# Forward pass mixing sliding-window attention, mLSTM, MLP, MoBA/stick-breaking and PEER

A Trainium2 kernel in Tile, and a series of changes to it. Each change is traced through the code, then its result is given.

The residual stream X stays in SBUF as eight blocks of 128 features by 256 tokens, and the operands of every dense weight product are split into high and low F32R parts that TensorE combines with three matmuls. `Weights` streams the weights through three raw buffers on the sync queue, while ScalarE and VectorE split them into five-deep `whi` and `wlo` halves. Eight PSUM banks are shared by the tags mm (3), ac (4) and sd (1), and the evacuation of each `prod_t` and `prod_m` product is deferred through `pending` until `flush()`. Attention heads, mLSTM heads and routing run as Python generators in three lanes, which `tick()` advances between matmuls so that their instructions interleave with the dense products. Tile derives the semaphores and slot waits, and the code's emitted order under `tc.manual_schedule()` decides what stands in front of what.

## The inputs

The reference program's inputs, by name, type and shape:

~~~text
x: float32 [1, 256, 1024]
norm_mix_g: float32 [2, 1024]
w_in: float32 [2, 1024, 6664]
conv_w: float32 [2, 4, 1024]
conv_b: float32 [2, 1024]
b_igate: float32 [2, 4]
b_fgate: float32 [2, 4]
mlstm_norm_g: float32 [2, 1024]
attn_sinks: float32 [2, 16]
rel_bias: float32 [32, 16]
w_branch_m: float32 [2, 1024, 1024]
w_branch_a: float32 [2, 1024, 1024]
w_out: float32 [2, 1024, 1024]
norm_mlp_g: float32 [2, 1024]
w_up: float32 [2, 1024, 4096]
w_down: float32 [2, 4096, 1024]
final_norm_g: float32 [1024]
norm1_g_2: float32 [1, 1024]
w_in_2: float32 [1, 1024, 5120]
w_out_moba_2: float32 [1, 512, 1024]
w_out_sb_2: float32 [1, 512, 1024]
w_mix_out_2: float32 [1, 1024, 1024]
norm2_g_2: float32 [1, 1024]
peer_w_q_2: float32 [1, 1024, 2048]
peer_sub_keys_2: float32 [1, 8, 2, 128, 128]
peer_u_2: float32 [1, 16384, 1024]
peer_v_2: float32 [1, 16384, 1024]
final_norm_g_2: float32 [1024]
~~~

## The kernel

This version passes the check below. Parts that the changes do not touch are left out, as marked.

~~~python
import math
from collections import deque
import numpy as np
import concourse.bass as bass
import concourse.tile as tile
from concourse import mybir
F32 = mybir.dt.float32
F32R = mybir.dt.float32r
BF16 = mybir.dt.bfloat16
U32 = mybir.dt.uint32
AF = mybir.ActivationFunctionType
OP = mybir.AluOpType
PSUM = bass.MemoryType.PSUM
D = 1024
T = 256
KT = 8
EPS = 1e-6
NEG = -1e30
LOOK = 3
NA = 56
NB = 84
PK_G = 0
PK_CW = 56
PK_CB = PK_CW + 64
PK_BG = PK_CB + 16
PK_SK = PK_BG + 4
PK_WG = PK_SK + 32
PK_N = PK_WG + 320
C_ID = 0
C_IO = 128
C_TRI = 256
C_CM = 384
C_ZM = 640
C_OH = 1024
C_ON = 1408
C_N = 1792
Q_HEADS = [(j, 4 + j) if j < 4 else (4 + j, 8 + j) for j in range(8)]
# ... lines 38 to 93 left out
    def tk(w, j):
        k = w.shape[0] // 128
        n = 16 // k
        b = w[:, j * n * 128:(j + 1) * n * 128].reshape(k, 128, n, 128)
        return b.transpose(1, 2, 0, 3).reshape(128, 2048)
    def mk(w, c0, nc, k0):
        nk = 2048 // nc
        b = w[k0 * 128:(k0 + nk) * 128, c0:c0 + nc].reshape(nk, 128, nc)
        return b.transpose(1, 0, 2).reshape(128, 2048)
# ... lines 103 to 144 left out
    def colv(a):
        return a.reshape(-1, 128).T
# ... lines 147 to 194 left out
class Weights:
    def __init__(self, nc, pool, wst, order):
        self.nc, self.pool, self.wst, self.order = nc, pool, wst, order
        self.raw, self.halves = {}, {}
        self.loaded = self.split = self.used = 0
    def load(self):
        if self.loaded < len(self.order):
            t = self.pool.tile([128, 2048], F32, name="raw", tag="raw", bufs=3)
            self.nc.sync.dma_start(t, self.wst[self.loaded])
            self.raw[self.loaded] = t
            self.loaded += 1
    def pump(self, upto):
        nc = self.nc
        while self.split < min(upto, 2 * len(self.order)):
            p, h = divmod(self.split, 2)
            while self.loaded <= p:
                self.load()
            src = self.raw[p][:, h * 1024:(h + 1) * 1024]
            hi = self.pool.tile([128, 1024], F32R, name="whi", tag="whi", bufs=LOOK + 2)
            lo = self.pool.tile([128, 1024], F32R, name="wlo", tag="wlo", bufs=LOOK + 2)
            nc.scalar.copy(hi, src)
            nc.vector.tensor_sub(lo, src, hi.bitcast(F32))
            self.halves[self.split] = (hi, lo)
            self.split += 1
# ... lines 219 to 221 left out
    def get(self, nm):
        assert self.order[self.used // 2][0] == nm, (self.order[self.used // 2], nm)
        self.pump(self.used + 1 + LOOK)
        r = self.halves.pop(self.used)
        self.used += 1
        return r
    def get_all(self, nm, n):
        self.pump(self.used + LOOK + 2)
        r = [self.halves.pop(self.used + i) for i in range(n)]
        self.used += n
        assert self.order[(self.used - 1) // 2][0] == nm
        return r
def body(tc, wst, xt, pk_d, cst_d, alibi_d, mg_d, fg_d, sk_d, rb_d, out, upto=99, dbg=None):
    nc = tc.nc
    dbg = dbg or {}
    def dump(name, ap):
        if name in dbg:
            nc.sync.dma_start(dbg[name], ap)
    with tc.tile_pool(name="main", bufs=1) as sp, tc.tile_pool(name="wk", bufs=1) as wk, \
            tc.tile_pool(name="ws", bufs=1) as wp, tc.tile_pool(name="ps", bufs=1, space=PSUM) as ps, \
            tc.tile_pool(name="dr", bufs=1, space=bass.MemoryType.DRAM) as dr, tc.manual_schedule():
        pools = {}
        def slot(tag, dt=F32, n=2048):
            return pools["at"].tile([128, n], dt, name=tag, tag=tag)
        ws = Weights(nc, wp, wst, plan())
        mm, act, dve = nc.tensor.matmul, nc.scalar.activation, nc.vector
        def bank(tag, n):
            return ps.tile([128, 512], F32, name=tag, tag=tag, bufs=n)
        def mmb():
            return bank("mm", 3)
        def acb():
            return bank("ac", 4)
        def sdb():
            return bank("sd", 1)
        def v3(t, a, b, off=0):
            return t[:, off:off + a * b].rearrange("p (a b) -> p a b", a=a)
        def cat(o, n):
            return pools["cst"][:, o - 256:o - 256 + n]
        def r8(tag):
            return v3(slot(tag, F32R), 8, T)
        X = sp.tile([128, 8, T], F32, name="X")
        for j in range(4):
            nc.sync.dma_start(X[:, 2 * j:2 * j + 2], xt[:, 512 * j:512 * j + 512].rearrange("p (a b) -> p a b", a=2))
        pk = wk.tile([128, PK_N], F32, name="pk")
        nc.scalar.dma_start(pk, pk_d)
        cst = wk.tile([128, 256], F32, name="cst")
        nc.scalar.dma_start(cst, cst_d[:, :256])
        ws.load()
        ws.load()
        ident = cst[:, C_ID:C_ID + 128]
        iota = cst[:, C_IO:C_IO + 128]
        ones = wk.tile([128, 256], F32, name="ones")
        dve.memset(ones, 1.0)
        epsc = wk.tile([128, 1], F32, name="epsc")
        dve.memset(epsc, EPS)
        lanes = [deque(), deque(), deque()]
        clock = [0, 0.0, 1.0]
        pending = []
        def advance(lane):
            while lane:
                try:
                    next(lane[0])
                    return
                except StopIteration:
                    lane.popleft()
        def tick():
            clock[1] += clock[2]
            while clock[1] >= 1:
                clock[1] -= 1
                clock[0] ^= 1
                advance(lanes[clock[0]])
            advance(lanes[2])
        def start(gens, rate):
            clock[2] = rate
            for i, g in enumerate(gens):
                lanes[i % 2].append(g)
            return gens
        def finish(gens):
            while any(g.gi_frame is not None for g in gens):
                for lane in lanes:
                    advance(lane)
        def drain(which=(0, 1, 2)):
            while any(lanes[i] for i in which):
                for i in which:
                    advance(lanes[i])
        def flush():
            while pending:
                pending.pop(0)()
        def three(out_ap, hi, lo, ah, al, first, last):
            mm(out_ap, hi, ah, start=first, stop=False, skip_group_check=True)
            mm(out_ap, hi, al, start=False, stop=False, skip_group_check=True)
            mm(out_ap, lo, ah, start=False, stop=last, skip_group_check=True)
        def prod_t(nm, act_parts, done, n, nk=KT, outer=False, k2=False, mid=None, keep=False):
            if k2:
                ah, al = [{k: t[:, k // 2, k % 2] for k in range(nk)} for t in act_parts]
            else:
                ah, al = [{k: t[:, k] for k in range(nk)} for t in act_parts]
            def step(p, b, w, k, o):
                s = slice(o * 128, o * 128 + 128)
                three(p[:, b * T:b * T + T], w[0][:, s], w[1][:, s], ah[k], al[k], k == 0 and b == 0, k == nk - 1)
            def first(k):
                if k == 1:
                    flush()
            for j in range(n):
                p = mmb()
                if nk == KT and outer and j == 0:
                    w = ws.get_all(nm, 2)
                    for k in range(nk):
                        for b in range(2):
                            step(p, b, w[b], k, k)
                        first(k)
                        if k % 2 and k < 7:
                            tick()
                elif nk == KT:
                    for b in range(2):
                        w = ws.get(nm)
                        for k in range(nk):
                            step(p, b, w, k, k)
                            first(k)
                            if k == 3 or (k == 7 and b == 0):
                                tick()
                else:
                    w = ws.get(nm)
                    for b in range(2):
                        for k in range(nk):
                            step(p, b, w, k, b * nk + k)
                            first(k)
                        if b == 0:
                            tick()
                if j == 0 and mid:
                    pending.append(mid)
                pending.append(lambda j=j, p=p: done(j, p))
                tick()
            if not keep:
                flush()
        def prod_m(nm, act_parts, done, n, nc_):
            ah, al = act_parts
            kh = 1024 // nc_
            for j in range(n):
                p = [mmb(), mmb()]
                for h in range(KT // kh):
                    hi, lo = ws.get(nm)
                    for t in range(2):
                        o = p[t][:, :nc_]
                        for kk in range(kh):
                            k = h * kh + kk
                            s = slice(kk * nc_, (kk + 1) * nc_)
                            a, b = ah[:, k, t * 128:t * 128 + 128], al[:, k, t * 128:t * 128 + 128]
                            mm(o, a, hi[:, s], start=k == 0, stop=False)
                            mm(o, a, lo[:, s], start=False, stop=False)
                            mm(o, b, hi[:, s], start=False, stop=k == KT - 1)
                        if h == 0 and t == 0:
                            flush()
                        if h < KT // kh - 1 or t == 0:
                            tick()
                pending.append(lambda j=j, p=p: done(j, p))
                tick()
            flush()
        def parts(hi, lo, src):
            nc.scalar.copy(hi, src)
            dve.tensor_sub(lo, src, hi.bitcast(F32))
        def b2(t):
            return t[:, None, :].to_broadcast([128, 2, T])
        H = [sp.tile([128, 8, T], F32R, name=n) for n in ("Hh", "Hl")]
        acc = wk.tile([128, 512], F32, name="acc")
        R = wk.tile([128, T + 2], F32, name="R")
        Rb, rt = R[:, :T], R[:, T:]
        Rb8 = wk.tile([128, T], F32, name="Rb8")
        gff = wk.tile([128, 8], F32, name="gff")
        def gain(i):
            return pk[:, PK_G + 8 * i:PK_G + 8 * i + 8]
        def sum_sq(j, a, g=None):
            sq = a if j == 0 else wk.tile([128, 512], F32, name="sq", bufs=2)
            if g is None:
                act(v3(sq, 2, T), X[:, 2 * j:2 * j + 2], AF.Square)
            else:
                for b in range(2):
                    act(sq[:, b * T:b * T + T], X[:, 2 * j + b], AF.Square, scale=g[:, 2 * j + b:2 * j + b + 1])
            if j:
                dve.tensor_add(a, a, sq)
        def norm_pair(j, g):
            for k in (2 * j, 2 * j + 1):
                act(H[0][:, k], X[:, k], AF.Identity, scale=g[:, k:k + 1])
            for k in (2 * j, 2 * j + 1):
                dve.scalar_tensor_tensor(H[1][:, k], X[:, k], g[:, k:k + 1], H[0][:, k].bitcast(F32),
                                         op0=OP.mult, op1=OP.subtract)
        def norm_sums(g2=None, acc2=None):
            for j in range(4):
                sum_sq(j, acc)
            if g2 is not None:
                for j in range(4):
                    sum_sq(j, acc2, g2)
        def token_sums(a):
            dve.tensor_add(a[:, :T], a[:, :T], a[:, T:])
            p = sdb()
            mm(p[:, :T], ones[:, :128], a[:, :T], start=True, stop=True)
            for t in range(2):
                mm(p[:, T + t:T + t + 1], a[:, t * 128:t * 128 + 128], ones[:, :1], start=True, stop=True,
                   skip_group_check=True)
            return p[:, :T + 2]
        def mean_r():
            s = wk.tile([128, T + 2], F32, name="std", bufs=1)
            act(s, token_sums(acc), AF.Sqrt, scale=1.0 / D, bias=epsc)
            dve.reciprocal(R, s)
            dve.tensor_scalar_mul(Rb8, Rb, 0.125)
        def mean_r2(acc2):
            mean_r()
            p = token_sums(acc2)
            s = wk.tile([128, T + 2], F32, name="std", bufs=1)
# ... lines 431 to 434 left out
            r1 = pools["at"].tile([128, T], F32, name="r1", tag="junk")
# ... lines 436 to 438 left out
            def rest():
                for k in range(KT):
                    dve.scalar_tensor_tensor(X[:, k], X[:, k], gain(6)[:, k:k + 1], r1, op0=OP.mult, op1=OP.mult)
                    if k % 2:
                        yield
            lanes[2].append(rest())
        BT = []
        def bias_table():
            BT.extend(v3(slot(f"BT{i}"), 8, T) for i in range(2))
            tmp = slot("MQ")
            rb = wk.tile([32, 16], F32, name="rb")
            nc.scalar.dma_start(rb, rb_d)
            oh = tmp[:, :768]
            nc.scalar.dma_start(oh, cst_d[:, C_OH:])
            p = sdb()
            mm(p[:16, :384], rb, oh[:32, :384], start=True, stop=True)
            row = tmp[:16, 768:1152]
            dve.tensor_add(row, p[:16, :384], oh[:16, 384:768])
            d = dr.tile([16, 128, 384], F32, name="toep")
            nc.gpsimd.dma_start(d, row[:, None, :].to_broadcast([16, 128, 384]))
            for i in range(2):
                src = bass.AP(tensor=d.tensor, offset=d.offset + 8 * i * 128 * 384 + 127,
                              ap=[[383, 128], [128 * 384, 8], [1, 256]])
                nc.gpsimd.dma_start(BT[i], src)
        O_ = {}
        def soft_head(j, e, Q, K, V, kblk, vcol, bias, sink, Y):
            at = pools["at"]
            sm = at.tile([128, 12], F32, name="sm", bufs=2)
            r = slice(64 * e, 64 * e + 64)
            p = acb()
            q, k = Q[r, j], K[r, kblk]
            mm(p[:, :128], q[:, :128], k[:, :128], start=True, stop=True)
            mm(p[:, 128:384], q[:, 128:], k, start=True, stop=True, skip_group_check=True)
            yield
            L = at.tile([128, 384], F32, name="L", bufs=2)
            ow = ((0, 128), (128, 256))
            for b, (o, w) in enumerate(ow):
                dve.tensor_tensor_reduce(L[:, o:o + w], p[:, o:o + w], bias[:, 256 - w:], 1.0,
                                         NEG if sink is None else sink, op0=OP.add, op1=OP.max,
                                         accum_out=sm[:, b:b + 1])
            dve.tensor_scalar_mul(sm[:, 2:4], sm[:, :2], -1.0)
            for b, (o, w) in enumerate(ow):
                act(L[:, o:o + w], L[:, o:o + w], AF.Exp, bias=sm[:, 2 + b:3 + b], accum_out=sm[:, 4 + b:5 + b])
            if sink is not None:
                act(sm[:, 6:8], sm[:, 2:4], AF.Exp, bias=sink)
            yield
            if sink is not None:
                dve.tensor_add(sm[:, 4:6], sm[:, 4:6], sm[:, 6:8])
            dve.reciprocal(sm[:, 8:10], sm[:, 4:6])
            p = acb()
            for i in range(3):
                nc.tensor.transpose(p[:, i * 128:i * 128 + 128], L[:, i * 128:i * 128 + 128], ident)
            P = at.tile([128, 384], F32, name="PT", bufs=2)
            nc.scalar.copy(P, p[:, :384])
            yield
            yield from values(j, e, P, V[:, :, vcol:vcol + 64], sm[:, 8:10], Y)
        def values(j, e, P, v, rden, Y):
            p = acb()
            mm(p[:, :64], P[:, :128], v[:, 0], start=True, stop=True, skip_group_check=True)
            mm(p[:, 64:128], P[:, 128:256], v[:, 0], start=False, stop=False, skip_group_check=True)
            mm(p[:, 64:128], P[:, 256:384], v[:, 1], start=False, stop=True, skip_group_check=True)
            both = j in O_
            O = O_.pop(j) if both else pools["at"].tile([128, 2, 128], F32, name="O", bufs=2)
            if not both:
                O_[j] = O
            o, p3 = O[:, :, 64 * e:64 * e + 64], v3(p, 2, 64)
            if rden is None:
                nc.scalar.copy(o, p3)
            else:
                dve.tensor_tensor(o, p3, rden[:, :, None].to_broadcast([128, 2, 64]), op=OP.mult)
            yield
            if both:
                p = acb()
                for b in range(2):
                    nc.tensor.transpose(p[:, b * 128:b * 128 + 128], O[:, b], ident)
                parts(Y[0][:, j], Y[1][:, j], p[:, :T])
                yield
        def stick_head(j, e, Q, K, V, Y):
            at = pools["at"]
            r = slice(64 * e, 64 * e + 64)
            q, k = Q[r, j], K[r, j]
            p = acb()
            mm(p[:, :T], k[:, :128], q, start=True, stop=True)
            mm(p[:, T:384], k[:, 128:], q[:, 128:], start=True, stop=True, skip_group_check=True)
            yield
            z = at.tile([128, 384], F32, name="L", bufs=2)
            s = at.tile([128, 384], F32, name="PT", bufs=2)
# ... lines 526 to 532 left out
            tri = cat(C_TRI, 128)
            p = acb()
            mm(p[:, :T], tri, s[:, :T], start=True, stop=False, skip_group_check=True)
            mm(p[:, 128:T], ones[:, :128], s[:, T:384], start=False, stop=True, skip_group_check=True)
# ... lines 537 to 543 left out
        def mixer(l):
            CV, MQt, MV, MOt = slot("CV", n=8 * 259), slot("MQ"), slot("MV", n=8 * 257), slot("MO")
            MQ, MO = v3(MQt, 8, T), v3(MOt, 2, 1024)
            AQ, KV = v3(slot("AQ"), 8, T), slot("KV")
            GBt = slot("GB")
            GB = v3(GBt, 8, T)
            HA = (r8("HA"), r8("HB"))
            AK, AV = v3(KV, 2, T), v3(KV, 2, 256, off=512)
# ... lines 552 to 556 left out
            wg = [pools["at"].tile([128, 160], F32R, name=n, tag="O", bufs=2) for n in ("wgh", "wgl")]
            parts(wg[0], wg[1], pk[:, PK_WG + 160 * l:PK_WG + 160 * l + 160])
            def ev_scaled(dst, r):
                def f(j, p):
                    dve.tensor_tensor(dst[:, 2 * j:2 * j + 2], v3(p, 2, T), b2(r), op=OP.mult)
                return f
            prod_t("aq", H, ev_scaled(AQ, Rb8), 4, outer=True, mid=mean_r)
            prod_t("ak", H, ev_scaled(AK, Rb), 1)
            def ev_av(j, p):
                for t in range(2):
                    act(AV[:, t], p[t][:, :256], AF.Copy, scale=rt[:, t:t + 1])
            prod_m("av", H, ev_av, 1, 256)
            G = acc[:4].rearrange("p (a b) -> p a b", a=2)
# ... lines 570 to 583 left out
            def ev_mqk(j, p):
                dve.tensor_tensor(CVx[:, 2 * j:2 * j + 2, 3:], v3(p, 2, T), b2(Rb), op=OP.mult)
# ... lines 586 to 602 left out
            def ev_mv(j, p):
                for t in range(2):
                    act(MV4[:, t, 2 * j:2 * j + 2, :256], v3(p[t], 2, 256), AF.Copy, scale=rt[:, t:t + 1])
            prod_m("mv", H, ev_mv, 2, 512)
            def ev_mo(j, p):
                for t in range(2):
                    act(MO[:, t, 512 * j:512 * j + 512], p[t], AF.Copy, scale=rt[:, t:t + 1])
            prod_m("mo", H, ev_mo, 2, 512)
            act(MOt, MOt, AF.Sigmoid)
            HM = []
            acol = wk.tile([128, 2, 4], F32, name="acol")
            expm = wk.tile([128, 2, 4], F32, name="expm")
            nM = pools["at"].tile([4, T], F32, name="nM")
            def gates():
                ig, F = G[:, 0], G[:, 1]
                ww = pools["at"].tile([128, 2, T], F32, name="ww", tag="hm", bufs=2)
# ... lines 619 to 643 left out
            def mlstm(h):
                if True:
# ... lines 646 to 651 left out
                    W = pools["at"].tile([128, 384], F32, name="L", bufs=2)
# ... lines 653 to 658 left out
                    P = pools["at"].tile([128, 384], F32, name="PT", bufs=2)
                    dve.scalar_tensor_tensor(P, kq[:, :384], 128 ** -0.5, W, op0=OP.mult, op1=OP.mult)
                    yield
                    N = [acb(), acb()]
# ... lines 663 to 665 left out
                    sm = wk.tile([128, 24], F32, name="sm", bufs=3)
                    junk = pools["at"].tile([128, 256], F32, name="junk")
# ... lines 668 to 680 left out
                    hm = pools["at"].tile([128, 2, 256], F32, name="hm", bufs=2)
# ... lines 682 to 695 left out
            def ev_ba(j, p):
                s = slice(2 * j, 2 * j + 2)
                dve.tensor_tensor(GB[:, s], v3(p, 2, T), GB[:, s], op=OP.mult)
            finish(swa)
            prod_t("ba", HA, ev_ba, 4)
            GAt = slot("HA")
            GA = v3(GAt, 8, T)
            prod_t("ga", H, ev_scaled(GA, Rb), 4)
            drain()
            act(GAt, GAt, AF.Sigmoid)
            Y = (r8("HB"), r8("KV"))
            prod_t("bm", HM, merge(GA, GB, Y), 4, k2=True)
            residual("wo", Y, gain(2 * l + 1))
        def merge(GA, GB, Y):
            def f(j, p):
                s = slice(2 * j, 2 * j + 2)
                dve.tensor_tensor(GA[:, s], v3(p, 2, T), GA[:, s], op=OP.mult)
                dve.tensor_add(GA[:, s], GA[:, s], GB[:, s])
                parts(Y[0][:, s], Y[1][:, s], GA[:, s])
            return f
        def residual(nm, Y, g):
            def ev(j, p):
                dve.tensor_add(X[:, 2 * j:2 * j + 2], v3(p, 2, T), X[:, 2 * j:2 * j + 2])
                norm_pair(j, g)
            prod_t(nm, Y, ev, 4, outer=True)
            norm_sums()
        def mlp(g, g2=None, acc2=None):
            U = (v3(slot("CV", F32R), 4, 512), v3(slot("MQ", F32R), 4, 512))
            RL = slot("MV")
            banks = [acb() for _ in range(4)]
            def ev_up(j, p):
                rl = RL[:, 512 * (j % 4):512 * (j % 4) + 512]
                sq = wk.tile([128, 512], F32, name="sq", bufs=2)
                dve.scalar_tensor_tensor(v3(rl, 2, T), v3(p, 2, T), 0.0, b2(Rb), op0=OP.max, op1=OP.mult)
                act(sq, rl, AF.Square)
                parts(U[0][:, j % 4], U[1][:, j % 4], sq)
            def down(kt, w, bs):
                hi, lo = w
                i, o = (kt // 2) % 4, (kt % 2) * T
                for b in bs:
                    if b == 1:
                        flush()
                    for c in (2 * b, 2 * b + 1):
                        s = slice(c * 128, c * 128 + 128)
                        three(banks[b][:, (c % 2) * T:(c % 2) * T + T], hi[:, s], lo[:, s],
                              U[0][:, i, o:o + T], U[1][:, i, o:o + T], kt == 0 and c % 2 == 0, kt == 31)
            for j in range(16):
                prod_t("up", H, lambda _, p, j=j: ev_up(j, p), 1, outer=j == 0, mid=None if j else mean_r,
                       keep=True)
                if 0 < j:
                    for h in range(2):
                        down(2 * j - 2 + h, ws.get("dn"), range(4))
            w = ws.get_all("dn", 2)
            for b in range(4):
                for i in range(2):
                    down(30 + i, w[i], [b])
                dve.tensor_add(X[:, 2 * b:2 * b + 2], v3(banks[b], 2, T), X[:, 2 * b:2 * b + 2])
                norm_pair(b, g)
            norm_sums(g2, acc2)
        def mixer2(acc2):
            ALI = v3(slot("BT0"), 8, T)
            nc.gpsimd.dma_start(ALI, alibi_d.rearrange("p (a b) -> p a b", a=8))
            qk = [slot("MV"), slot("MO")]
            QA, KA, QB, KB = [v3(qk[i // 2], 4, T, off=1024 * (i % 2)) for i in range(4)]
            vv = slot("KV")
            VA, VB = v3(vv, 2, 512), v3(vv, 2, 512, off=1024)
            GAt, GBt = slot("HA"), slot("GB")
            GA, GB = v3(GAt, 8, T), v3(GBt, 8, T)
            ya, yb = slot("AQ", F32R), slot("HB", F32R)
            YA = (v3(ya, 4, T), v3(ya, 4, T, off=1024))
            YB = (v3(yb, 4, T), v3(yb, 4, T, off=1024))
            Y = (r8("CV"), r8("MQ"))
            def ev(dst, r):
                def f(j, p):
                    dve.tensor_tensor(dst[:, 2 * j:2 * j + 2], v3(p, 2, T), b2(r), op=OP.mult)
                return f
            def ev_v(dst):
                def f(j, p):
                    for t in range(2):
                        act(dst[:, t], p[t], AF.Copy, scale=rt[:, t:t + 1])
                return f
            prod_t("qa", H, ev(QA, Rb8), 2, outer=True, mid=lambda: mean_r2(acc2))
            prod_t("ka", H, ev(KA, Rb), 2)
            prod_m("va", H, ev_v(VA), 1, 512)
            moba = start([soft_head(j, e, QA, KA, VA, j, 128 * j + 64 * e, ALI[:, 2 * j + e], None, YA)
                          for j in range(4) for e in range(2)], 1.5)
            prod_t("qb", H, ev(QB, Rb8), 2)
            prod_t("kb", H, ev(KB, Rb), 2)
            prod_m("vb", H, ev_v(VB), 1, 512)
            stick = start([stick_head(j, e, QB, KB, VB, YB) for j in range(4) for e in range(2)], 1.5)
            prod_t("g2a", H, ev(GA, Rb), 4)
            prod_t("g2b", H, ev(GB, Rb), 4)
            act(GAt, GAt, AF.Sigmoid)
            act(GBt, GBt, AF.Sigmoid)
            def ev_om(j, p):
                s = slice(2 * j, 2 * j + 2)
                dve.tensor_tensor(GA[:, s], v3(p, 2, T), GA[:, s], op=OP.mult)
            finish(moba)
            prod_t("om", YA, ev_om, 4, nk=4)
            finish(stick)
            prod_t("os", YB, merge(GB, GA, Y), 4, nk=4)
            residual("mix", Y, gain(5))
        def peer():
            Af = pools["pr"].tile([128, NB * T], F32, name="A")
            A = v3(Af, NB, T)
            H2 = H
            def part(col, n):
                return Af[:, col:col + n]
            o = NA * T
            SK = v3(part(o, 2048), 16, 128)
            nc.gpsimd.dma_start(SK, sk_d.rearrange("p (a b) -> p a b", a=16))
            cs, jf, ju, cp = [part(o + 256 * i, 256).rearrange("p (t k) -> p t k", t=2) for i in range(4)]
            ju, cp = ju.bitcast(U32), cp.bitcast(U32)
            ef = part(o + 1024, 512).rearrange("p (t q k) -> p t q k", t=2, q=2)
            itf = part(o + 1536, 512).rearrange("p (t h k) -> p t h k", t=2, h=16)
            qs = [part(o + 2048, 512), part(o + 2560, 512)]
            st = part(o + 3072, 512).rearrange("p (t h k) -> p t h k", t=2, h=16)
            it = part(o + 3584, 512).bitcast(U32).rearrange("p (t h k) -> p t h k", t=2, h=16)
            CAND = v3(part(o + 4096, 8 * 136), 8, 136)
            OHT = part(o + 5184, 1024)
            jj = part(o + 6208, 512).rearrange("p (a k) -> p a k", a=4)
            SC = v3(part(o - 4096, 4096), 32, 128)
            i1T, i2T = [pools["pr"].tile([128, T], BF16, name=n) for n in ("i1T", "i2T")]
            gT = pools["pr"].tile([128, T], F32, name="gT")
            gp = pools["pr"].tile([128, 3, T], BF16, name="gp")
            io8 = pools["pr"].tile([128, 128, 8], BF16, name="io8")
            dve.tensor_copy(io8, iota[:, :, None].to_broadcast([128, 128, 8]))
            def normed():
                for k in range(KT):
                    t = pools["pr"].tile([128, T], F32, name="nt", bufs=2)
                    dve.scalar_tensor_tensor(t, X[:, k], gain(5)[:, k:k + 1], Rb, op0=OP.mult, op1=OP.mult)
                    parts(H2[0][:, k], H2[1][:, k], t)
            def top16(vals, idx, src, scr):
                dve.max(out=vals[:, :8], in_=src)
                dve.max_index(out=idx[:, :8], in_max=vals[:, :8], in_values=src)
                dve.match_replace(out=scr, in_to_replace=vals[:, :8], in_values=src, imm_value=-3e38)
                yield
                dve.max(out=vals[:, 8:], in_=scr)
                dve.max_index(out=idx[:, 8:], in_max=vals[:, 8:], in_values=scr)
                yield
            def ev_q(j, p):
                q = qs[j % 2]
                dve.tensor_tensor(v3(q, 2, T), v3(p, 2, T), b2(Rb), op=OP.mult)
                p = acb()
                for b in range(2):
                    for t in range(2):
                        o = (2 * b + t) * 128
                        mm(p[:, o:o + 128], q[:, b * T + t * 128:b * T + t * 128 + 128], SK[:, 2 * j + b],
                           start=True, stop=True, skip_group_check=True)
                nc.scalar.copy(SC[:, 4 * j:4 * j + 4], v3(p, 4, 128))
                lanes[2].append(keys(j))
            def keys(j):
                for b in range(2):
                    for t in range(2):
                        scr = pools["pr"].tile([128, 128], F32, name="scr")
                        yield from top16(st[:, t, 2 * j + b], it[:, t, 2 * j + b], SC[:, 4 * j + 2 * b + t], scr)
            def route():
                for t in range(2):
                    dve.tensor_copy(itf[:, t], it[:, t])
                    s4 = st[:, t].rearrange("p (h q) k -> p h q k", q=2)
                    for h in (0, 4):
                        a = s4[:, h:h + 4, 0, :8, None].to_broadcast([128, 4, 8, 16])
                        b = s4[:, h:h + 4, 1, None, :].to_broadcast([128, 4, 8, 16])
                        dve.tensor_tensor(CAND[:, h:h + 4, :128].rearrange("p h (i j) -> p h i j", i=8), a, b, op=OP.add)
                        yield
                    dve.tensor_tensor(CAND[:, :, 128:], s4[:, :, 0, 8:], s4[:, :, 1, :1].to_broadcast([128, 8, 8]),
                                      op=OP.add)
                    for h in range(8):
                        k = slice(16 * h, 16 * h + 16)
                        yield from top16(cs[:, t, k], cp[:, t, k], CAND[:, h], CAND[:, h])
                    dve.tensor_scalar(ju[:, 0], cp[:, t], 4, None, op0=OP.logical_shift_right)
# ... lines 867 to 873 left out
                    for q in range(2):
                        for h in (0, 4):
                            k = slice(16 * h, 16 * h + 64)
                            o = OHT.rearrange("p (k j) -> p k j", j=16)
                            dve.tensor_tensor(o, jf[:, q, k, None].to_broadcast([128, 64, 16]),
                                              iota[:, None, :16].to_broadcast([128, 64, 16]), op=OP.is_equal)
                            yield
                            o4 = OHT.rearrange("p (h k j) -> p h k j", h=4, k=16)
                            dve.tensor_tensor(o4, o4, i4[:, h:h + 4, q, None, :].to_broadcast([128, 4, 16, 16]),
                                              op=OP.mult)
                            yield
# ... lines 885 to 887 left out
                    mx = wk.tile([128, 8], F32, name="mx", bufs=2)
                    dve.tensor_copy(mx, g[:, :, 0])
                    dve.tensor_tensor(g, g, mx[:, :, None].to_broadcast([128, 8, 16]), op=OP.subtract)
                    act(g, g, AF.Exp)
                    yield
                    dve.tensor_reduce(out=mx, in_=g, axis=mybir.AxisListType.X, op=OP.add)
                    dve.reciprocal(mx, mx)
                    dve.tensor_tensor(g, g, mx[:, :, None].to_broadcast([128, 8, 16]), op=OP.mult)
                    for _ in range(3):
                        yield
                    p = acb()
                    nc.tensor.transpose(p[:, :128], ef[:, t, 0], ident)
                    nc.tensor.transpose(p[:, 128:256], ef[:, t, 1], ident)
                    nc.tensor.transpose(p[:, 256:384], cs[:, t], ident)
                    for i, d in enumerate((i1T, i2T, gT)):
                        nc.scalar.copy(d[:, t * 128:t * 128 + 128], p[:, i * 128:i * 128 + 128])
# ... lines 904 to 909 left out
            def gate_blocks(i0, n, dst, psum):
                def one_hot(out, src, c0, c, t0):
                    dve.tensor_tensor(out, io8[:, c0:c0 + c], src[:, None, t0:t0 + 8].to_broadcast([128, c, 8]),
                                      op=OP.is_equal)
                def scale(t0, p):
                    d = dst[:, :n, t0:t0 + 8]
                    dve.tensor_tensor(d, d, p[:, :8 * n].rearrange("p (t i) -> p i t", t=8), op=OP.mult)
                def mms(t0, o2, o1):
                    p = psum()
                    for i in range(8):
                        for q in range(3):
                            mm(p[:, i * n:i * n + n], o2[:, :, i], o1[:, q, :n, i], start=i == 0 and q == 0,
                               stop=q == 2, skip_group_check=True)
                    return t0, p
                last = None
                for t0 in range(0, T, 8):
                    o2 = pools["pr"].tile([128, 128, 8], BF16, name="o2", bufs=2)
                    e1 = pools["pr"].tile([128, NA, 8], BF16, name="e1")
                    o1 = pools["pr"].tile([128, 3, NA, 8], BF16, name="o1", bufs=2)
# ... lines 929 to 932 left out
                    one_hot(e1[:, :n], i1T, i0, n, t0)
                    dve.tensor_tensor(o1[:, :, :n], e1[:, None, :n].to_broadcast([128, 3, n, 8]),
                                      gp[:, :, None, t0:t0 + 8].to_broadcast([128, 3, n, 8]), op=OP.mult)
                    if last:
                        scale(*last)
# ... lines 938 to 946 left out
            def ev_u(i):
                def f(_, p):
                    act(A[:, i:i + 2], v3(p, 2, T), AF.Gelu)
                return f
            def us(a, b, at=0):
                for i in range(a, b, 2):
                    prod_t("u", H2, ev_u(i - at), 1, outer=i == 0, keep=True)
# ... lines 954 to 960 left out
            def split_w(j):
                i = (2 * j) % NB
                w = (wk.tile([128, 2, T], F32R, name="wvh", tag="sq", bufs=2),
                     pools["pr"].tile([128, 2, T], F32R, name="wvl", bufs=2))
                parts(w[0], w[1], A[:, i:i + 2])
                return w
            def prod_v(j, w):
                if j == 0:
                    for i in range(4):
                        banks[i] = acb()
                last = j == 63
                hl = ws.get_all("v", 2) if last else None
                for b in range(2):
                    hi, lo = hl[b] if last else ws.get("v")
                    for i in range(4):
                        if i == 2:
                            tick()
                        t, n = divmod(i, 2)
                        a, c = w[0][:, b, t * 128:t * 128 + 128], w[1][:, b, t * 128:t * 128 + 128]
                        s = slice(512 * n, 512 * n + 512)
                        mm(banks[i], a, hi[:, s], start=j == 0 and b == 0, stop=False)
                        mm(banks[i], a, lo[:, s], start=False, stop=False)
                        mm(banks[i], c, hi[:, s], start=False, stop=last and b == 1)
                    tick()
            rest = 128 - NB
            lanes[2].append(gate_blocks(NA, NB - NA, A[:, NA:], sdb))
            w = split_w(0)
            for j in range(64):
                prod_v(j, w)
                if 2 * j < rest:
                    us(NB + 2 * j, NB + 2 * j + 2, NB)
                    if 2 * j == rest - 2:
                        flush()
                        drain()
                        lanes[2].append(gate_blocks(NB, rest, A, sdb))
                if 2 * j + 2 == NB:
                    drain()
                if j < 63:
                    w = split_w(j + 1)
            fin(banks, Af)
        def fin(banks, Af):
            sm = wk.tile([128, 24], F32, name="sm", bufs=3)
            XT = v3(Af[:, 12288:14336], 2, D)
            gtb = Af[:, 14336:14336 + D]
            nc.gpsimd.dma_start(gtb, bass.AP(tensor=fg_d.tensor, offset=fg_d.offset, ap=[[0, 128], [1, D]]))
            for t in range(2):
                for n in range(2):
                    xs = XT[:, t, 512 * n:512 * n + 512]
                    p = mmb()
                    for c in range(4):
                        nc.tensor.transpose(p[:, c * 128:c * 128 + 128], X[:, 4 * n + c, t * 128:t * 128 + 128], ident)
                    nc.scalar.copy(xs, p)
            for t in range(2):
# ... lines 1014 to 1019 left out
                dve.reciprocal(sm[:, 4 + t:5 + t], sm[:, 2 + t:3 + t])
                dve.scalar_tensor_tensor(XT[:, t], XT[:, t], sm[:, 4 + t:5 + t], gtb, op0=OP.mult, op1=OP.mult)
                nc.sync.dma_start(out[0, t * 128:t * 128 + 128], XT[:, t])
        with tc.tile_pool(name="at", bufs=1) as pools["at"]:
# ... lines 1024 to 1028 left out
            pools["cst"] = pools["at"].tile([128, C_OH - 256], F32, name="catt")
# ... lines 1030 to 1044 left out
        with tc.tile_pool(name="pr", bufs=1) as pools["pr"]:
            peer()
_OUTS = [((1, T, D), "float32")]
def kernel(**inputs):
# ... lines 1049 to 1052 left out
    for name, a in lay_out(inputs).items():
        arrays[f"in_{name}_dram"] = a
        args.append(nc.dram_tensor(f"in_{name}_dram", a.shape, mybir.dt.from_np(a.dtype), kind="ExternalInput").ap())
    for i, (shape, dtype) in enumerate(_OUTS):
        dt = mybir.dt.from_np(np.dtype(dtype))
        args.append(nc.dram_tensor(f"out_{i}_dram", shape, dt, kind="ExternalOutput").ap())
# ... lines 1059 to 1063 left out
~~~

## The check

Each version is built for the chip and then run in the instruction-level simulator with its race detector on. The run must end, and the outputs must be finite and agree with the reference within bounds. A version can fail by a data race (a PSUM bank conflict among them), a semaphore race, a deadlock, NaN or inf, wrong values, a read of memory that it has not written, or a refusal by the build. The simulator fills memory that was never written with NaN and refuses most reads of bytes that still belong to an earlier tile. Tile gives a tile its slot at its first write; tiles of one tag take their slots in the order in which the code first writes them, while other ready work may be reordered; a deadlock over slots is found when the kernel is built.

## Change 1, to the kernel above

~~~diff
--- before.py
+++ after.py
@@ -329,6 +329,8 @@
                     for k in range(nk):
                         for b in range(2):
                             step(p, b, w[b], k, k)
+                        if k == 4 and mid:
+                            mid()
                         first(k)
                         if k % 2 and k < 7:
                             tick()
~~~

The change calls mid inside prod_t's outer branch at k == 4 and keeps the existing line that appends mid to pending after the first block. Two things are to be checked: whether token_sums folds the upper half of acc into the lower exactly once per norm, and whether the rest() generator queued by mean_r2 scales X exactly once.

`token_sums` runs `dve.tensor_add(a[:, :T], a[:, :T], a[:, T:])` in place. `mid` is now called at `k == 4` of block 0, and the remaining `pending.append(mid)` lets `flush()` call it again at `k == 1` of the next block. The upper half of `acc` is added twice in every such norm. That fault is numerical, and the build would not show it.

For "qa", `mid` is `mean_r2`. Its first call queues `rest()`, whose eight reads of `r1` are emitted two per advance. Two ticks precede the second call, one at `k == 5` and one after block 0, so at most four reads are out. Those for `X[:, 4]` to `X[:, 7]` follow later.

The second call makes another `r1` under `tag="junk"` in pool "at", where `bufs=1` gives one slot. Its write needs that slot, the slot needs the four outstanding reads, and `tc.manual_schedule()` keeps those reads behind the write. The circle is closed, and the build stops there, before X could be scaled twice.

Verdict: it deadlocks.

Result: the version deadlocked.

~~~text
DeadlockException: Deadlock detected!
Tile raw_10133 (needed by I-10134, InstDMACopy from kernel.py::203) is waiting for a slot of tag 'raw' (without tag= or offset=, a tile's tag is its name) of pool 'ws' (bufs=3); all of that tag's slots are held by raw_10070, raw_9892, raw_9978.
Tile r1_10005 (needed by I-10006, InstTensorCopy from kernel.py::438) is waiting for a slot of tag 'junk' of pool 'at' (bufs=1); all of that tag's slots are held by r1_9947.
Tile mm_10128 (needed by I-10135, InstMatmult from kernel.py::311) is waiting for a slot of tag 'mm' (without tag= or offset=, a tile's tag is its name) of pool 'ps' (bufs=3); all of that tag's slots are held by mm_10065, mm_9887, mm_9973.
[cut]
~~~

## Change 2, to the kernel above

This one passes the check and is taken as given; later changes start from it.

~~~diff
--- before.py
+++ after.py
@@ -248,11 +248,11 @@
         def bank(tag, n):
             return ps.tile([128, 512], F32, name=tag, tag=tag, bufs=n)
         def mmb():
-            return bank("mm", 3)
+            return bank("mm", 2)
         def acb():
             return bank("ac", 4)
         def sdb():
-            return bank("sd", 1)
+            return bank("sd", 2)
         def v3(t, a, b, off=0):
             return t[:, off:off + a * b].rearrange("p (a b) -> p a b", a=a)
         def cat(o, n):
@@ -329,6 +329,8 @@
                     for k in range(nk):
                         for b in range(2):
                             step(p, b, w[b], k, k)
+                        if k == 4 and mid:
+                            mid()
                         first(k)
                         if k % 2 and k < 7:
                             tick()
@@ -348,8 +350,6 @@
                             first(k)
                         if b == 0:
                             tick()
-                if j == 0 and mid:
-                    pending.append(mid)
                 pending.append(lambda j=j, p=p: done(j, p))
                 tick()
             if not keep:
@@ -358,21 +358,21 @@
             ah, al = act_parts
             kh = 1024 // nc_
             for j in range(n):
-                p = [mmb(), mmb()]
+                p = [mmb(), sdb()]
                 for h in range(KT // kh):
                     hi, lo = ws.get(nm)
-                    for t in range(2):
-                        o = p[t][:, :nc_]
-                        for kk in range(kh):
-                            k = h * kh + kk
-                            s = slice(kk * nc_, (kk + 1) * nc_)
+                    if h == 1:
+                        flush()
+                    for kk in range(kh):
+                        k = h * kh + kk
+                        s = slice(kk * nc_, (kk + 1) * nc_)
+                        for t in range(2):
                             a, b = ah[:, k, t * 128:t * 128 + 128], al[:, k, t * 128:t * 128 + 128]
+                            o = p[t][:, :nc_]
                             mm(o, a, hi[:, s], start=k == 0, stop=False)
                             mm(o, a, lo[:, s], start=False, stop=False)
                             mm(o, b, hi[:, s], start=False, stop=k == KT - 1)
-                        if h == 0 and t == 0:
-                            flush()
-                        if h < KT // kh - 1 or t == 0:
+                        if kk % (kh // 2) == kh // 2 - 1 and k < KT - 1:
                             tick()
                 pending.append(lambda j=j, p=p: done(j, p))
                 tick()
@@ -493,7 +493,7 @@
             yield
             yield from values(j, e, P, V[:, :, vcol:vcol + 64], sm[:, 8:10], Y)
         def values(j, e, P, v, rden, Y):
-            p = acb()
+            p = sdb()
             mm(p[:, :64], P[:, :128], v[:, 0], start=True, stop=True, skip_group_check=True)
             mm(p[:, 64:128], P[:, 128:256], v[:, 0], start=False, stop=False, skip_group_check=True)
             mm(p[:, 64:128], P[:, 256:384], v[:, 1], start=False, stop=True, skip_group_check=True)
@@ -733,22 +733,20 @@
                 hi, lo = w
                 i, o = (kt // 2) % 4, (kt % 2) * T
                 for b in bs:
-                    if b == 1:
-                        flush()
                     for c in (2 * b, 2 * b + 1):
                         s = slice(c * 128, c * 128 + 128)
                         three(banks[b][:, (c % 2) * T:(c % 2) * T + T], hi[:, s], lo[:, s],
                               U[0][:, i, o:o + T], U[1][:, i, o:o + T], kt == 0 and c % 2 == 0, kt == 31)
             for j in range(16):
-                prod_t("up", H, lambda _, p, j=j: ev_up(j, p), 1, outer=j == 0, mid=None if j else mean_r,
-                       keep=True)
-                if 0 < j:
+                prod_t("up", H, lambda _, p, j=j: ev_up(j, p), 1, outer=j == 0, mid=mean_r, keep=True)
+                if 0 < j < 15:
                     for h in range(2):
                         down(2 * j - 2 + h, ws.get("dn"), range(4))
-            w = ws.get_all("dn", 2)
+            flush()
+            w = ws.get_all("dn", 4)
             for b in range(4):
-                for i in range(2):
-                    down(30 + i, w[i], [b])
+                for i in range(4):
+                    down(28 + i, w[i], [b])
                 dve.tensor_add(X[:, 2 * b:2 * b + 2], v3(banks[b], 2, T), X[:, 2 * b:2 * b + 2])
                 norm_pair(b, g)
             norm_sums(g2, acc2)
@@ -893,8 +891,7 @@
                     dve.tensor_reduce(out=mx, in_=g, axis=mybir.AxisListType.X, op=OP.add)
                     dve.reciprocal(mx, mx)
                     dve.tensor_tensor(g, g, mx[:, :, None].to_broadcast([128, 8, 16]), op=OP.mult)
-                    for _ in range(3):
-                        yield
+                    yield
                     p = acb()
                     nc.tensor.transpose(p[:, :128], ef[:, t, 0], ident)
                     nc.tensor.transpose(p[:, 128:256], ef[:, t, 1], ident)
~~~

## Change 3, on top of change 2

~~~diff
--- before.py
+++ after.py
@@ -455,11 +455,11 @@
             row = tmp[:16, 768:1152]
             dve.tensor_add(row, p[:16, :384], oh[:16, 384:768])
             d = dr.tile([16, 128, 384], F32, name="toep")
-            nc.gpsimd.dma_start(d, row[:, None, :].to_broadcast([16, 128, 384]))
+            nc.scalar.dma_start(d, row[:, None, :].to_broadcast([16, 128, 384]))
             for i in range(2):
                 src = bass.AP(tensor=d.tensor, offset=d.offset + 8 * i * 128 * 384 + 127,
                               ap=[[383, 128], [128 * 384, 8], [1, 256]])
-                nc.gpsimd.dma_start(BT[i], src)
+                nc.scalar.dma_start(BT[i], src)
         O_ = {}
         def soft_head(j, e, Q, K, V, kblk, vcol, bias, sink, Y):
             at = pools["at"]
~~~

The change issues the three DMAs that write toep and read it back into BT from the scalar queue instead of the gpsimd queue. Two things are to be checked: whether both reads through the hand-built bass.AP wait until the write of d has landed, and whether ScalarE's stream, held at these DMAs, delays nothing that they themselves wait for.

`d` is a tile of pool "dr", and `src` is built with `tensor=d.tensor`, so both reads are accesses of the tile that the first DMA writes. The largest index is 393216 + 127 + 127·383 + 7·49152 + 255 = 786303, inside the 786432 elements of `d`. Tile therefore makes each read wait on the write's completion semaphore. The old shared queue never supplied that order: the Trainium skill's page "DMA: Bandwidth & Descriptors" says that one queue does not order two DMAs and that the semaphore does. The wait now sits on ScalarE. All three transfers are plain float32 copies, which its queue can issue.

The write of `d` waits for `row`, which `dve.tensor_add` makes from `oh` and one matmul of `rb` and `oh`. Both inputs come from `nc.scalar.dma_start` lines that ScalarE issued a few lines earlier. The reads wait for `d`. Each of these producers is emitted before the DMA that needs it, so none stands behind the held ScalarE stream, and no circle can form.

Verdict: it passes the check.

Result: the version passed the check.

## Change 4, on top of change 2

~~~diff
--- before.py
+++ after.py
@@ -788,9 +788,8 @@
             def ev_om(j, p):
                 s = slice(2 * j, 2 * j + 2)
                 dve.tensor_tensor(GA[:, s], v3(p, 2, T), GA[:, s], op=OP.mult)
-            finish(moba)
             prod_t("om", YA, ev_om, 4, nk=4)
-            finish(stick)
+            drain()
             prod_t("os", YB, merge(GB, GA, Y), 4, nk=4)
             residual("mix", Y, gain(5))
         def peer():
@@ -801,7 +800,7 @@
                 return Af[:, col:col + n]
             o = NA * T
             SK = v3(part(o, 2048), 16, 128)
-            nc.gpsimd.dma_start(SK, sk_d.rearrange("p (a b) -> p a b", a=16))
+            nc.scalar.dma_start(SK, sk_d.rearrange("p (a b) -> p a b", a=16))
             cs, jf, ju, cp = [part(o + 256 * i, 256).rearrange("p (t k) -> p t k", t=2) for i in range(4)]
             ju, cp = ju.bitcast(U32), cp.bitcast(U32)
             ef = part(o + 1024, 512).rearrange("p (t q k) -> p t q k", t=2, q=2)
@@ -999,7 +998,7 @@
             sm = wk.tile([128, 24], F32, name="sm", bufs=3)
             XT = v3(Af[:, 12288:14336], 2, D)
             gtb = Af[:, 14336:14336 + D]
-            nc.gpsimd.dma_start(gtb, bass.AP(tensor=fg_d.tensor, offset=fg_d.offset, ap=[[0, 128], [1, D]]))
+            nc.scalar.dma_start(gtb, bass.AP(tensor=fg_d.tensor, offset=fg_d.offset, ap=[[0, 128], [1, D]]))
             for t in range(2):
                 for n in range(2):
                     xs = XT[:, t, 512 * n:512 * n + 512]
~~~

The change removes finish(moba) before the om product, replaces finish(stick) with drain(), and issues the SK and gtb loads from the scalar queue. Two things are to be checked: whether every moba generator has written its share of YA before prod_t("om") reads it, and whether the SK and gtb loads wait for all earlier users of the bytes they overwrite.

`moba` puts four generators into each of lanes 0 and 1. A `soft_head` with its `values` takes at most five advances, and a finished one is popped within the next advance, so a lane needs at most 20. Each block of "qb", "kb", "g2a" and "g2b" ticks four times, which gives 8 + 8 + 16 + 16; "vb" ticks 7 + 1 times. At rate 1.5 the 56 ticks make 84 advances, 42 per lane. `stick` is queued behind `moba`, so all writes of YA are emitted before "om" reads it. `drain()` then empties every lane, `stick` included, before "os" reads YB.

The SK load is the first write of tile A, in a pool opened after "at" is closed, so it waits for the release of any tile whose bytes A takes. `gtb` covers columns 14336 to 15359, which are blocks 56 to 59. Those are last read by `split_w(28)` and `split_w(29)`; the gate blocks emitted after them write only blocks 0 to 43, and the last `us` call comes earlier, at `j == 21`. Tile holds the load for these earlier accesses, whichever queue issues it. Both loads wait for work that is emitted before them, so the held ScalarE stream blocks none of it.

Verdict: it passes the check.

Result: the version passed the check.
